# A change to a kernel

A Trainium2 kernel in Tile. Each change is traced through the code before it is run; then its result is given, and at the end why.

## The inputs

From the reference program:

~~~python
D_MODEL = 1024
BATCH = 1
SEQ = 512
DEPTH = 1
D_RNN = D_MODEL
N_RNN_BLOCKS = 16
RNN_BLOCK = D_RNN // N_RNN_BLOCKS
RNN_CONV_W = 4
RNN_CONV_LEFT = 2
RG_C = 8.0
N_DIR = 2
N_HEADS = 8
HEAD_DIM = 64
V_DIM = 2 * HEAD_DIM
ATTN_WIDTH = N_HEADS * V_DIM
QK_WIDTH = N_HEADS * 2 * HEAD_DIM
ROPE_DIM = HEAD_DIM // 4
ROPE_THETA = 500000.0
Q_BLOCK = 128
N_BRANCHES = 2
D_FF = 2816
FFN_CONV_W = 3
FFN_CONV_LEFT = 1
N_MOD = 6
NORM_EPS = 1e-6
IN_SIZES = (D_RNN, D_RNN, QK_WIDTH, QK_WIDTH, ATTN_WIDTH, N_BRANCHES * D_MODEL)
IN_COLS = sum(IN_SIZES)
IN_SPLITS = tuple(int(v) for v in np.cumsum(IN_SIZES)[:-1])
kernel_name = "hybrid_rglru_diffattn_convffn_encoder_block"
_first_inputs = setup_inputs
~~~

The reference program's inputs, by name, type and shape:

~~~text
x: float32 [1, 512, 1024]
c: float32 [1, 1024]
positions: int32 [1, 512]
w_ada: float32 [1, 1024, 6144]
b_ada: float32 [1, 6144]
norm1_g: float32 [1, 1024]
w_in: float32 [1, 1024, 7168]
conv_rnn_w: float32 [1, 4, 1024]
conv_rnn_b: float32 [1, 1024]
w_rg_a: float32 [1, 2, 16, 64, 64]
b_rg_a: float32 [1, 2, 1024]
w_rg_i: float32 [1, 2, 16, 64, 64]
b_rg_i: float32 [1, 2, 1024]
rg_lambda: float32 [1, 2, 1024]
w_rnn_o: float32 [1, 1024, 1024]
lam_q1: float32 [1, 64]
lam_k1: float32 [1, 64]
lam_q2: float32 [1, 64]
lam_k2: float32 [1, 64]
subln_g: float32 [1, 128]
w_attn_o: float32 [1, 1024, 1024]
w_out: float32 [1, 1024, 1024]
norm2_g: float32 [1, 1024]
w_up: float32 [1, 1024, 5632]
conv_ffn_w: float32 [1, 3, 5632]
conv_ffn_b: float32 [1, 5632]
w_down: float32 [1, 2816, 1024]
final_g: float32 [1024]
~~~

## The kernel

This version passes the check below. Parts that the changes do not touch are left out, as marked.

~~~python
import math
from collections import deque
from contextlib import ExitStack
import numpy as np
import concourse.bass as bass
import concourse.tile as tile
from concourse import mybir
F32 = mybir.dt.float32
F32R = mybir.dt.float32r
I32 = mybir.dt.int32
AF = mybir.ActivationFunctionType
ALU = mybir.AluOpType
AX = mybir.AxisListType
P = 128
D = 1024
S = 512
NK = D // P
HEADS = 8
DFF = 2816
NF = DFF // P
EPS = 1e-6
LAM_INIT = 0.8 - 0.6 * math.exp(0.0)
SLOTS = 74
LAG, LAGP = 2, 2
WARM = 6, 2, 4
ADAPS, ADAPS0 = 8, 21
ADA, ADA0, ADAN = 1, 5, 2
FILL = dict(first=48, gate=15, decay=24, scan=18)
STEP = 9, 9
HI, LO = 0, 1
POOL_LOW = tuple(range(31, 60, 3))
SOFT = 2, 2, 1
NORM = 2, 3
LAST = (5,) * 4 + (4,) * 4
UPN = 1
CONV = 2, 2, 2
TRIG = 50
GS = 1, 1, 0, 1
GQ, GK = 1, 0
GBA = tuple(range(8))
FETCH, AHEAD = 4, 2
VEC = {}
_n = 0
for _name, _w in (
    ("c", 8), ("b_ada", 48), ("norm1_g", 8), ("conv_rnn_w", 32), ("conv_rnn_b", 8),
    ("b_rg_a", 16), ("b_rg_i", 16), ("rg_lambda", 16), ("subln_g", 1), ("norm2_g", 8),
    ("conv_ffn_w", 132), ("conv_ffn_b", 44), ("final_g", 8), ("lam_q", 2), ("lam_k", 2),
):
    VEC[_name] = (_n, _w)
    _n += _w
NVEC = _n
CI, CS, CF = 0, 128, 192
NCONST = 194
def build(nc, tc, ctx, a, out, dbg=None):
    V, A, G, T = nc.vector, nc.scalar, nc.gpsimd, nc.tensor
    sub, add, mult = ALU.subtract, ALU.add, ALU.mult
    PSUM = bass.MemoryType.PSUM
    keep = ctx.enter_context(tc.tile_pool(name="keep", bufs=1))
    heap = ctx.enter_context(tc.tile_pool(name="heap", bufs=1))
    wraw = ctx.enter_context(tc.tile_pool(name="wraw", bufs=4))
    wsp = ctx.enter_context(tc.tile_pool(name="wsp", bufs=4))
    tiny = ctx.enter_context(tc.tile_pool(name="tiny", bufs=4))
    pmm = ctx.enter_context(tc.tile_pool(name="pmm", bufs=2, space=PSUM))
    pone = ctx.enter_context(tc.tile_pool(name="pone", bufs=1, space=PSUM))
    psc = ctx.enter_context(tc.tile_pool(name="psc", bufs=2, space=PSUM))
    ctx.enter_context(tc.manual_schedule())
    unused, slot_of = deque(range(SLOTS)), {}
    def H(name, dt=F32):
        n = unused.popleft()
        t = heap.tile([P, S], dt, tag=f"s{n}", name=name)
        slot_of[id(t)] = n, t
        return t
    def free(*tiles):
        for t in tiles:
            if isinstance(t, (list, tuple)):
                free(*t)
            else:
                unused.append(slot_of.pop(id(t))[0])
    def bank(name):
        return pmm.tile([P, S], F32, tag="mm", name=name)
    nbank = [0]
    def bank_any(name):
        nbank[0] += 1
        return bank(name) if nbank[0] % 2 else bank1(name, "pt" if nbank[0] % 4 else "po")
    def bank1(name, tag):
        return pone.tile([P, S], F32, tag=tag, name=name)
    def bank2(name):
        return psc.tile([P, 2, S], F32, tag="sc", name=name)
    def dump(name, ap):
        if dbg is not None and name in dbg:
            nc.sync.dma_start(dbg[name], ap)
    now, tasks = [0], []
    def advance(task):
        n = next(task[1], None)
        if n is None:
            tasks.remove(task)
        else:
            task[0] = now[0] + n
    def spawn(gen, delay=0):
        task = [now[0] + delay, gen]
        tasks.append(task)
        if not delay:
            advance(task)
    def tick(n=1):
        for _ in range(n):
            now[0] += 1
            for task in list(tasks):
                if task[0] <= now[0]:
                    advance(task)
    def until(ready):
        while not ready():
            assert tasks
            tick()
    def low(hi, src, lo, engine=V):
        engine.tensor_tensor(lo, src, hi.bitcast(F32), sub)
    def mm3(ps, w, x, start, stop):
        T.matmul(ps, w[0], x[0], start=start, stop=False)
        T.matmul(ps, w[0], x[1], start=False, stop=False)
        T.matmul(ps, w[1], x[0], start=False, stop=stop)
    on_vector = [False]
    specs, raws, split_, fetched, popped = [], deque(), deque(), [0], [0]
    def load(src, n):
        raw = wraw.tile([P, n], F32, tag="raw", name=f"raw{fetched[0]}")
        nc.sync.dma_start(raw, src)
        return raw
    def fetch(ahead):
        while fetched[0] < min(len(specs), popped[0] + ahead):
            raws.append((load(*specs[fetched[0]]), specs[fetched[0]][1], fetched[0]))
            fetched[0] += 1
    def split_next(delay, first, second):
        raw, n, i = raws.popleft()
        w = []
        split_.append(w)
        def task():
            yield first
            hi = wsp.tile([P, n], F32R, tag="whi", name=f"whi_{i}")
            lo = wsp.tile([P, n], F32R, tag="wlo", name=f"wlo_{i}")
            if on_vector[0]:
                V.tensor_copy(hi, raw)
            else:
                A.copy(hi, raw)
            yield second
            low(hi, raw, lo, G if i in POOL_LOW else V)
            w.extend((hi, lo))
        spawn(task(), delay)
    def block():
        if not split_:
            split_next(0, 1, 1)
        w = split_.popleft()
        until(lambda: w)
        popped[0] += 1
        fetch(FETCH)
        n = 0
        while raws and len(split_) < AHEAD:
            split_next(1 + 4 * n, HI, LO)
            n += 1
        return w
    jobs, finished = deque(), [0]
    def dense(src, x, name, done, nk=NK, bank=bank):
        blocks = [(k, min(8, nk - k)) for k in range(0, nk, 8)]
        specs.extend((src[:, k * P : (k + n) * P], n * P) for k, n in blocks)
        def emit():
            ps = None
            for k0, n in blocks:
                w = block()
                ps = ps or bank(name)
                for k in range(n):
                    hi = w[0][:, k * P : (k + 1) * P]
                    T.matmul(ps, hi, x[k0 + k][0], start=k0 + k == 0, stop=False)
                    T.matmul(ps, hi, x[k0 + k][1], start=False, stop=False)
                    yield 2
                for k in range(n):
                    lo = w[1][:, k * P : (k + 1) * P]
                    T.matmul(ps, lo, x[k0 + k][0], start=False, stop=k0 + k == nk - 1)
                    yield 1
            spawn(done(ps))
        jobs.append(emit)
    def values(src, x, name, done):
        specs.extend((src[:, c * 1024 : c * 1024 + 1024], 1024) for c in range(2))
        def emit():
            ps, w = {}, []
            for t, c in ((0, 0), (2, 0), (0, 1), (1, 0), (1, 1), (2, 1), (3, 0), (3, 1)):
                if c == len(w):
                    w.append(block())
                if t // 2 not in ps:
                    ps[t // 2] = bank(f"{name}{t}")
                o = ps[t // 2][:, (t % 2) * 256 : (t % 2) * 256 + 256]
                for k in range(4):
                    ww = [b[:, k * 256 : k * 256 + 256] for b in w[c]]
                    xs = [b[:, t * P : (t + 1) * P] for b in x[4 * c + k]]
                    mm3(o, xs, ww, c + k == 0, c + k == 4)
                    yield 1.5
                if t % 2 and c:
                    spawn(done(t // 2, ps[t // 2]))
        jobs.append(emit)
    def stream():
        while jobs:
            yield from jobs.popleft()()
            finished[0] += 1
            yield 0
    st, owed, limit = stream(), [0], [1e9]
    def run(n):
        while n > 0 and finished[0] < limit[0]:
            r = next(st)
            n -= r
            owed[0] += r
            while owed[0] >= 3:
                owed[0] -= 3
                tick()
    vec = keep.tile([P, NVEC], F32, name="vec")
    con = keep.tile([P, NCONST], F32, name="con")
    nc.scalar.dma_start(vec, a["vec"])
    x = []
    for k in range(NK):
        t = H(f"x{k}")
        nc.sync.dma_start(t, a["xT"][k])
        x.append(t)
    nc.scalar.dma_start(con, a["const"])
    ident = con[:, CI : CI + P]
    def v(name, j=0, n=1):
        return vec[:, VEC[name][0] + j : VEC[name][0] + j + n]
    ones = keep.tile([P, P], F32, name="ones")
    G.memset(ones, 1.0)
    mod = keep.tile([P, 6, NK], F32, name="mod")
    bada = v("b_ada", 0, 48).rearrange("p (t k) -> p t k", t=6)
    cact = keep.tile([P, NK], F32, name="cact")
    sums_ada = {}
    def ada(g, wait=0, gap=0):
        accs = H(f"ada{g}")
        acc = [accs[:, :256], accs[:, 256:]]
        raws = []
        for c in range(4):
            raws.append(H(f"adaw{g}{c}"))
            nc.sync.dma_start(raws[c], a["w_ada"][g][:, c * S : c * S + S])
        yield wait
        for c, raw in enumerate(raws):
            w = [raw[:, :256], raw[:, 256:]]
            s = [cact[:, 2 * c + i : 2 * c + i + 1] for i in range(2)]
            if c == 0:
                V.tensor_scalar(acc[0], w[0], s[0], None, mult)
                A.activation(acc[1], w[1], AF.Copy, scale=s[1])
            else:
                V.scalar_tensor_tensor(acc[0], w[0], s[0], acc[0], mult, add)
                if c < 3:
                    t = H(f"adat{g}{c}")
                    A.activation(t[:, :256], w[1], AF.Copy, scale=s[1])
                    G.tensor_tensor(acc[1], acc[1], t[:, :256], add)
                    free(t)
                else:
                    V.scalar_tensor_tensor(acc[0], w[1], s[1], acc[0], mult, add)
            free(raw)
            yield gap
        V.tensor_tensor(acc[0], acc[0], acc[1], add)
        sums_ada[g] = accs
    def now_ada(g):
        for _ in ada(g):
            pass
    def ada_end(*groups):
        ps = bank1(f"adaps{groups[0]}", "pt")
        for n, g in enumerate(groups):
            until(lambda: g in sums_ada)
            accs = sums_ada.pop(g)
            for j in range(2):
                o = ps[:, 2 * n + j : 2 * n + j + 1]
                T.matmul(o, accs[:, j * P : (j + 1) * P], ones[:, 0:1], start=True, stop=True)
            free(accs)
        g, n = groups[0], 2 * len(groups)
        if g < 8:
            o, b = mod[:, 0:2, g], bada[:, 0:2, g]
        else:
            f = slice(2 * g, 2 * g + n)
            o, b = mod.rearrange("p t k -> p (t k)")[:, f], v("b_ada", 2 * g, n)
        V.tensor_tensor(o, ps[:, :n], b, add)
    def inverse_rms(ss, n, r, q):
        A.activation(r, ss, AF.Abs_reciprocal_sqrt, scale=1.0 / n)
        newton(ss, n, r, q)
    def newton(ss, n, r, q):
        V.tensor_tensor(q, r, r, mult)
        V.scalar_tensor_tensor(q, q, -0.5 / n, ss, mult, mult)
        V.scalar_tensor_tensor(r, q, 1.5, r, add, mult)
    gl, ga, gb, qk, vs, yab, mg, act, val, xg, xc, parts, gws, sums, squared = ({} for _ in range(15))
    x2 = []
    convs = [0]
    MASK = [(i + 8) % 16 if i < 16 else i for i in range(32)]
    def kept(store, name, scalar=()):
        def done(m):
            def task(ps):
                store[m] = H(f"{name}{m}")
                if m in scalar:
                    A.copy(store[m], ps)
                else:
                    V.tensor_copy(store[m], ps)
                yield
            return task
        return done
    def value(g):
        def task(t, ps):
            hi, lo = H(f"vs{g}{t}h", F32R), H(f"vs{g}{t}l", F32R)
            A.copy(hi, ps)
            yield 1
            low(hi, ps, lo)
            vs[g, t] = [(u, u.rearrange("p (u f) -> p u f", u=2)) for u in (hi, lo)]
        return task
    def rotary(head, j):
        def task(ps):
            nm = f"{head}{j}"
            t, sh = H("rt" + nm), H("rs" + nm)
            V.stream_shuffle(sh, ps, MASK)
            while len(angles) < 3:
                yield 1
            V.tensor_tensor(t, ps, cosT[j], mult)
            G.tensor_tensor(sh, sh, sinT[j], mult)
            yield 2
            G.tensor_tensor(t, t, sh, add)
            yield 2
            own, other = (slice(0, 64), slice(64, 128)), (slice(64, 128), slice(0, 64))
            if j == 0:
                qs = [H(f"qs{head}{c}", F32R) for c in range(2)]
                for c in range(2):
                    A.copy(qs[c][own[c]], t[own[c]])
                yield 1
                for c in range(2):
                    (G if GQ else V).tensor_tensor(qs[c][other[c]], t[own[c]], qs[c][own[c]].bitcast(F32), sub)
                    yield 1
                qk[head] = [qs]
            else:
                kh = [H(f"kh{head}{c}", F32R) for c in range(2)]
                kl = [H(f"kl{head}{c}", F32R) for c in range(2)]
                for c in range(2):
                    A.copy(kh[c][own[c]], t[own[c]])
                yield 1
                for c in range(2):
                    nc.sync.dma_start(kh[c][other[c]].bitcast(F32), kh[c][own[c]].bitcast(F32))
                    (G if GK else V).tensor_tensor(kl[c][own[c]], t[own[c]], kh[c][own[c]].bitcast(F32), sub)
                    yield 2
                for c in range(2):
                    nc.sync.dma_start(kl[c][other[c]].bitcast(F32), kl[c][own[c]].bitcast(F32))
                while head not in qk:
                    yield 1
                qk[head] += [kh, kl]
            free(t, sh)
        return task
    def gated(m):
        def task(ps):
            V.tensor_tensor(ga[m], ps, ga[m], mult)
            yield
        return task
    def merged(m):
        def task(ps):
            V.tensor_tensor(gb[m], ps, gb[m], mult)
            V.tensor_tensor(gb[m], gb[m], ga[m], add)
            yield 1
            if m == 3:
                dump("mg", gb[m])
            hi, lo = H(f"mg{m}h", F32R), H(f"mg{m}l", F32R)
            A.copy(hi, gb[m])
            yield 1
            low(hi, gb[m], lo)
            free(ga[m], gb[m])
            mg[m] = hi, lo
        return task
    def residual(m, t, name, f=slice(0, S), scaled=False):
        def task(ps):
            if name == "ss2" and f.start == 0:
                x[m] = H(f"xx{m}")
                nc.sync.dma_start(x[m], a["xT"][m])
            V.scalar_tensor_tensor(x[m][:, f], ps[:, f], mod[:, t, m : m + 1], x[m][:, f], mult, add)
            if (name, m) not in sums:
                sums[name, m] = H(f"{name}{m}")
            sq = sums[name, m]
            yield 1
            A.activation(sq[:, f], x[m][:, f], AF.Square)
            if scaled:
                xg[m] = H(f"xg{m}")
                A.activation(xg[m], x[m], AF.Copy, scale=v("final_g", m))
            yield 1
            if m == 1:
                V.scalar_tensor_tensor(sums[name, 0][:, f], sq[:, f], D * EPS / P, sums[name, 0][:, f], add, add)
            elif 1 < m < NK - 1:
                (G if m < NK - 2 else V).tensor_tensor(sums[name, 0][:, f], sums[name, 0][:, f], sq[:, f], add)
            if 0 < m < NK - 1 and f.stop == S:
                free(sums.pop((name, m)))
            squared[name, m, f.start] = True
            if f.stop - f.start == S:
                squared[name, m, S // 2] = True
        return task
    def conv(ps, name, w, b, left, order):
        o = H(name)
        A.activation(o, ps, AF.Identity, bias=b, scale=w(left))
        yield 1
        for k in order:
            s = k - left
            to, of = (slice(-s, S), slice(0, S + s)) if s < 0 else (slice(0, S - s), slice(s, S))
            V.scalar_tensor_tensor(o[:, to], ps[:, of], w(k), o[:, to], mult, add)
        return o
    def conv_rnn():
        taps = 0, 1, 3
        def w(m, k):
            return v("conv_rnn_w", 8 * k + m)
        def spans(k):
            s = k - 2
            return (slice(-s, S), slice(0, S + s)) if s < 0 else (slice(0, S - s), slice(s, S))
        def first_tap(m):
            xc[m] = H(f"xc{m}")
            A.activation(xc[m], xr[m], AF.Identity, bias=v("conv_rnn_b", m), scale=w(m, 2))
# ... lines 406 to 432 left out
    def gate_operand(m):
        hi, lo = H(f"xs{m}h", F32R), H(f"xs{m}l", F32R)
        A.copy(hi, xc[m])
        yield 1
        low(hi, xc[m], lo, G if GS[2] and m > 1 else V)
        parts[m] = hi, lo
    def gate_weights(m):
        raw = H(f"gwr{m}")
        nc.sync.dma_start(raw, a["w_rg"][m])
        yield 8
        hi, lo = H(f"gw{m}h", F32R), H(f"gw{m}l", F32R)
        A.copy(hi, raw)
        yield 1
        low(hi, raw, lo, G if GS[3] else V)
        free(raw)
        gws[m] = hi, lo
    def ffn(f, j):
        def task(ps):
            m = f + NF * j
            w = lambda k: v("conv_ffn_w", 44 * k + m)
            t = yield from conv(ps, f"fc{f}{j}", w, v("conv_ffn_b", m), 1, (0, 2))
            if j == 0:
                val[f] = t
                return
            yield 1
            A.activation(t, t, AF.Silu)
            yield 1
            G.tensor_tensor(t, t, val[f], mult)
            yield 2
            hi, lo = H(f"ac{f}h", F32R), H(f"ac{f}l", F32R)
            A.copy(hi, t)
            yield 1
            low(hi, t, lo)
            if f == NF - 1:
                dump("act", t)
            free(t, val[f])
            act[f] = hi, lo
        return task
    def xr7(ps):
        xr.append(ps)
        yield
    def last_down():
        k0 = range(0, NF, 8)
        specs.extend((a["w_down"][NK - 1][:, k * P : min(k + 8, NF) * P], min(8, NF - k) * P) for k in k0)
    yr, rg = kept(gl, "gl"), kept(ga, "ga")
    h2, xr, h = [], [], []
    def jobs_of_head(j):
        dense(a["w_q"][j], h, f"pq{j}", rotary(j, 0))
        dense(a["w_k"][j], h, f"pk{j}", rotary(j, 1))
        if j % 2 == 0:
            values(a["w_v"][j // 2], h, f"v{j // 2}", value(j // 2))
    dense(a["w_xr7"], h, "xr7", xr7, bank=lambda name: bank1(name, "pt"))
    for c in "y0 y1 y2 g0 g1 y3 y4 g2 g3 y5 y6 g4 g5 y7 g6 g7".split():
        m = int(c[1])
        if c[0] == "y":
            dense(a["w_yr"][m], h, f"yr{m}", yr(m))
        else:
            dense(a["w_ga"][m], h, f"ga{m}", rg(m))
    jobs_of_head(0)
    for m in range(NK):
        dense(a["w_rnn_o"][m], yab, f"ro{m}", gated(m), bank=bank_any)
    for j in range(1, HEADS):
        jobs_of_head(j)
    keep_b = kept(gb, "gb", GBA)
    for m in range(NK):
        dense(a["w_gb"][m], h, f"gb{m}", keep_b(m))
    on = {}
    for m in range(NK):
        dense(a["w_attn_o"][m], on, f"ao{m}", merged(m), bank=bank_any)
    for m in range(NK - 2):
        dense(a["w_out"][m], mg, f"op{m}", residual(m, 2, "ss2"), bank=bank_any)
    for f in range(2, NF):
        for j in range(2):
            dense(a["w_up"][f + NF * j], h2, f"up{f}{j}", ffn(f, j), bank=bank_any)
    for m in range(NK - 1):
        dense(a["w_down"][m], act, f"dn{m}", residual(m, 5, "ss3", scaled=True), NF, bank=bank_any)
    last_down()
    sp = keep.tile([P, 16], F32, name="sp")
    nsp = keep.tile([P, 16], F32, name="nsp")
    lp = keep.tile([P, 2], F32, name="lp")
    nlam = keep.tile([P, 1], F32, name="nlam")
    def rates():
        y, z, q = (keep.tile([P, 16], F32, name=f"sp{i}") for i in range(3))
        lam = v("rg_lambda", 0, 16)
        V.tensor_tensor(lp, v("lam_q", 0, 2), v("lam_k", 0, 2), mult)
        ps = bank1("lamps", "po")
        T.matmul(ps[:, 0:2], ones, lp, start=True, stop=True)
        A.activation(y, lam, AF.Abs)
        A.activation(y, y, AF.Exp, scale=-1.0)
# ... lines 522 to 539 left out
    HALVES = (slice(0, 256), slice(256, 512))
    warm = keep.tile([P, 1], F32, name="warm")
    am = keep.tile([P, 2, NK], F32, name="am")
    def warm_up(n):
        for _ in range(n):
            T.matmul(xr[0], zeros[:, :P], zeros, start=True, stop=True)
    zeros = H("zeros", F32R)
    V.memset(zeros.bitcast(F32), 0.0)
    wide = [bank2(f"xrw{m}") for m in range(2)]
# ... lines 549 to 578 left out
    whi = wsp.tile([P, 7 * P], F32R, tag="whi", name="whi0")
    wlo = wsp.tile([P, 7 * P], F32R, tag="wlo", name="wlo0")
# ... lines 581 to 588 left out
    f0, f1 = HALVES
# ... lines 590 to 619 left out
    whi = wsp.tile([P, 7 * P], F32R, tag="whi", name="whi_1")
    A.copy(whi, w1)
    hf = {}
    def scaled_x(k):
        hf[k] = H(f"hf{k}")
        G.tensor_tensor(hf[k], x[k], rstd, mult)
        free(x[k])
    scaled_x(1)
    for k in range(NK):
# ... lines 629 to 633 left out
        for n, (i, j, m, f) in enumerate(passes):
# ... lines 635 to 652 left out
            if n == (ADAPS if k else ADAPS0) and k + 1 < NK:
# ... lines 654 to 659 left out
                wlo = wsp.tile([P, 7 * P], F32R, tag="wlo", name=f"wlo_{k + 1}")
                V.tensor_tensor(wlo, w1, whi.bitcast(F32), sub)
                following = whi, wlo
                if k + 2 < NK:
# ... lines 664 to 666 left out
                    whi = wsp.tile([P, 7 * P], F32R, tag="whi", name=f"whi_{k + 2}")
# ... lines 668 to 678 left out
    def turns():
        posi, ang, n1 = H("posi", I32), H("ang"), H("n1")
        nc.sync.dma_start(posi, a["positions"].broadcast_to([P, S]))
        yield 12
        V.tensor_copy(n1, posi)
        V.tensor_scalar(ang, n1, con[:, CF : CF + 1], None, mult)
        MAGIC = 12582912.0
        c1 = 6.28125
        c2 = float(np.float32(np.round((2 * math.pi - c1) * 2**21) / 2**21))
        c3 = float(np.float32(2 * math.pi - c1 - c2))
        pi_lo = float(np.nextafter(np.float32(math.pi), np.float32(0)))
        for o, turn, shift in ((sinT[1], 0.0, 0.0), (cosT[1], 0.25, 1.0)):
            n2 = o
            yield 4
            V.tensor_scalar(n1, ang, 1.0 / (2 * math.pi), turn, mult, add)
            V.tensor_scalar(n1, n1, MAGIC, MAGIC, add, sub)
            yield 4
            V.scalar_tensor_tensor(n2, n1, -c1, ang, mult, add)
            if shift:
                V.tensor_scalar(n2, n2, float(np.float32(math.pi / 2)), None, add)
            yield 4
            V.scalar_tensor_tensor(n2, n1, -c2, n2, mult, add)
            V.scalar_tensor_tensor(n2, n1, -c3, n2, mult, add)
            V.tensor_scalar(n2, n2, pi_lo, -pi_lo, ALU.min, ALU.max)
            angles.append(o)
        free(posi, ang, n1)
    def turned():
        until(lambda: len(angles) == 2)
        for o in angles:
            A.activation(o, o, AF.Sin)
        def signed():
            yield 3
            V.tensor_scalar(sinT[1], sinT[1], con[:, CF + 1 : CF + 2], None, mult)
            V.tensor_scalar(sinT[0], sinT[1], 0.125, None, mult)
            V.tensor_scalar(cosT[0], cosT[1], 0.125, None, mult)
            angles.append(0)
        spawn(signed())
        dump("cos", cosT[1])
    def gates(b):
        un = []
        def gate(m, d, pri, r, i):
            A.activation(r, pri[:, 0, :], AF.Sigmoid, bias=v("b_rg_a", 8 * d + m))
            A.activation(i, pri[:, 1, :], AF.Sigmoid, bias=v("b_rg_i", 8 * d + m))
            yield 2
            G.tensor_tensor(i, i, xc[m], mult)
            if d:
                free(xc[m])
        for m in (2 * b, 2 * b + 1):
            until(lambda: m in parts and m in gws)
            xs, gw = parts.pop(m), gws.pop(m)
            for d in range(2):
                if m == 0:
                    until(lambda: convs[0] >= (4, 6)[d])
                pri = bank2(f"pri{m}{d}")
                for i, j in ((0, d), (1, 2 + d)):
                    mm3(pri[:, i, :], [t[:, j * P : (j + 1) * P] for t in gw], xs, True, True)
                    tick()
                r, i = H(f"r{m}{d}"), H(f"i{m}{d}")
                spawn(gate(m, d, pri, r, i))
                un.append((m, d, r, i))
                run(FILL["gate"])
            free(xs, gw)
        for m in (2 * b - 4, 2 * b - 3):
            if m >= 0:
                until(lambda: m in ga)
                A.activation(ga[m], ga[m], AF.Sigmoid)
        return un
    def decays(un):
        r = []
        def decay(r_, dec, th):
            V.tensor_tensor(r_, dec, dec, mult)
            V.scalar_tensor_tensor(th, r_, 1.0, th, add, mult)
            yield
        for m, d, r_, i in un:
            c = 8 * d + m
            dec, th = H(f"dec{m}{d}"), H(f"th{m}{d}")
            A.activation(dec, r_, AF.Exp, scale=nsp[:, c : c + 1])
            A.activation(th, r_, AF.Tanh, scale=sp[:, c : c + 1])
            spawn(decay(r_, dec, th), 2)
            r.append((m, d, r_, i, dec, th))
            run(FILL["decay"] / 4)
        return r
    def scans(b, un):
        hd = {}
        def scan(m, d, r, i, dec, th):
            G.tensor_tensor(i, i, th, mult)
            yield 2
            if d == 0:
                V.tensor_tensor_scan(r, dec, i, 0.0, mult, add)
            else:
                V.tensor_tensor_scan(r[:, ::-1], dec[:, ::-1], i[:, ::-1], 0.0, mult, add)
            free(i, dec, th)
            hd[d] = r
            if d == 0:
                return
            other = hd[0]
            yield 1
            (G if GS[0] else V).tensor_tensor(r, r, other, add)
            free(other)
            if m == 3:
                dump("hr", r)
            yield 2 if GS[0] else 1
            V.tensor_tensor(r, r, gl[m], mult)
            free(gl[m])
            yield 1
            hi, lo = H(f"ya{m}h", F32R), H(f"ya{m}l", F32R)
            A.copy(hi, r)
            yield 2
            low(hi, r, lo, G if GS[1] else V)
            free(r)
            yab[m] = hi, lo
        for m in (2 * b, 2 * b + 1):
            until(lambda: m in gl)
            A.activation(gl[m], gl[m], AF.Gelu_apprx_tanh)
        for u in un:
            A.activation(u[5], u[5], AF.Sqrt)
            spawn(scan(*u), 1)
            run(FILL["scan"] / 4)
    spawn(turns(), TRIG)
    spawn(gate_weights(2), 20)
    spawn(gate_weights(3), 24)
    run(FILL["first"])
    un = gates(0)
    on_vector[0] = True
    for b in range(NK // 2):
        un = decays(un)
        for m in (2 * b + 2, 2 * b + 3):
            if m < NK:
                spawn(gate_operand(m), 2 * (m % 2))
        scans(b, un)
        if b == 1:
            turned()
        for m in (2 * b + 4, 2 * b + 5):
            if m < NK:
                spawn(gate_weights(m), 4 + 8 * (m % 2))
        if b + 1 < NK // 2:
            un = gates(b + 1)
    limit[0] = 1 + 16 + 3
    run(1e9)
    on_vector[0] = False
    for m in range(4, NK):
        A.activation(ga[m], ga[m], AF.Sigmoid)
    until(lambda: len(yab) == NK)
    for g in range(8, 16):
        limit[0] += 1
        spawn(ada(g, 8, 1))
        run(1e9)
    until(lambda: len(sums_ada) == 8)
    free([yab[m] for m in range(NK)])
    ada_end(*range(8, 16))
    dump("ma", ga[3])
    oT, wt, po, p = {}, {}, {}, {}
    def softmax(n, head, qt, sc):
        nm = f"{head}{qt}"
        mx = tiny.tile([P, 2], F32, tag="mx", name=f"mx{nm}")
        sm = tiny.tile([P, 2], F32, tag="sm", name=f"sm{nm}")
        V.tensor_reduce(mx, sc, AX.X, ALU.max, negate=True)
# ... lines 836 to 842 left out
        A.activation(e[0], e[0], AF.Copy, scale=sm[:, 0:1])
# ... lines 844 to 847 left out
    def scores(n, head, qt):
        until(lambda: len(qk.get(head, ())) == 3)
        qs, kh, kl = qk[head]
        sc = bank2(f"sc{head}{qt}")
        f = slice(qt * P, (qt + 1) * P)
        for c in range(2):
            T.matmul(sc[:, c, :], qs[c][:, f], kh[c], start=True, stop=False)
            T.matmul(sc[:, c, :], qs[c][:, f], kl[c], start=False, stop=True)
        tick()
        spawn(softmax(n, head, qt, sc))
        if qt == 3:
            free(qk.pop(head))
    def transposed(n, head, qt):
        until(lambda: n in p)
        if qt % 2 == 0:
            wt[head, qt // 2] = [[H(f"wt{n}{head}{qt}{i}", F32R) for i in range(2)] for n in "hl"]
        w = wt[head, qt // 2]
        pt = bank1(f"pt{head}{qt}", "pt")
        src = p.pop(n)
        for k in range(4):
            T.transpose(pt[:, k * P : (k + 1) * P], src[:, k * P : (k + 1) * P], ident)
        free(src)
        f = slice((qt % 2) * P, (qt % 2) * P + P)
        pt = pt.rearrange("p (i u q) -> p i u q", i=2, u=2)
        both = [[t[i].rearrange("p (u q) -> p u q", u=2)[:, :, f] for t in w] for i in range(2)]
        def parted():
            for i in range(2):
                A.copy(both[i][0], pt[:, i])
            yield 1
            for i in range(2):
                low(both[i][0], pt[:, i], both[i][1])
            if qt % 2:
                w.append(True)
        spawn(parted())
    def product(head, half):
        w = wt.pop((head, half))
        until(lambda: len(w) == 3 and (head // 2, 1) in vs)
# ... lines 885 to 895 left out
        if half == 1 or head == HEADS - 1:
            g = f if head == HEADS - 1 else slice(0, S)
            A.copy(oT[head][:, g], po[head][:, g])
        if half == 1:
            if head == 3:
                dump("o", oT[head])
            if head % 2 == 1:
                free([[t for t, _ in vs[head // 2, i]] for i in range(2)])
    squares, heads = {}, range(HEADS)
    def square(j, f):
        sq = H(f"osq{j}{f.start}")
        sqs = [H(f"osqs{j}{f.start}{i}", F32R) for i in "hl"]
        A.activation(sq[:, f], oT[j][:, f], AF.Square)
        A.copy(sqs[0][:, f], sq[:, f])
        yield 2
        V.scalar_tensor_tensor(sqs[1][:, f], sq[:, f], EPS, sqs[0][:, f].bitcast(F32), add, sub)
        free(sq)
        for g in HALVES:
            if f.start <= g.start and g.stop <= f.stop:
                squares[j, g.start] = sqs
    def head_sums(i, js):
        f = HALVES[i]
        for j in js:
            until(lambda: (j, f.start) in squares)
            sqs = squares[j, f.start]
            for c in range(2):
                w = sel[:, 8 * j : 8 * j + 8]
                T.matmul(ssh[:8, i, :256], w, sqs[c][:, f], start=j + c == 0, stop=j + c == HEADS)
            if i or j == HEADS - 1:
                free(sqs)
    def head_rows(i):
        f = HALVES[i]
        inverse_rms(ssh[:8, i, :256], P, rh[:8, f], rhq[:8, f])
        yield 3
        A.copy(rhs[0][:8, f], rh[:8, f])
        yield 1
        V.tensor_tensor(rhs[1][:8, f], rh[:8, f], rhs[0][:8, f].bitcast(F32), sub)
        rows.append(i)
    def normal(j, rb, f):
        if j not in ons:
            ons[j] = H(f"on{j}h", F32R), H(f"on{j}l", F32R)
        V.scalar_tensor_tensor(oT[j][:, f], oT[j][:, f], gsub, rb, mult, mult)
        yield 1
        A.copy(ons[j][0][:, f], oT[j][:, f])
        yield 1
        low(ons[j][0][:, f], oT[j][:, f], ons[j][1][:, f], G if j % 2 else V)
        if f.start:
            free(oT[j])
            on[j] = ons[j]
    rows, ons = [], {}
    def head_norms(i, n):
        f = HALVES[i]
        until(lambda: i in rows)
        for j in heads:
            if j % 4 == 0:
                wide = bank2(f"rb{i}{j}")
            rb = wide[:, j % 2, (j % 4 // 2) * 256 : (j % 4 // 2) * 256 + 256]
            for c in range(2):
                T.matmul(rb, selb[j // 4][:, (j % 4) * P : (j % 4) * P + P], rhs[c][:, f], start=c == 0, stop=c == 1)
            spawn(normal(j, rb, f))
            run(n)
    limit[0] += 7 * 2 + 3 + 8
    steps = [(head, qt) for head in range(HEADS) for qt in range(4)]
    for n in range(len(steps) + LAG + LAGP):
        if n < len(steps):
            scores(n, *steps[n])
        if n == len(steps) - 2:
            gsub = keep.tile([P, 1], F32, name="gsub")
            V.tensor_scalar(gsub, v("subln_g"), 1.0 - LAM_INIT, None, mult)
            sel = H("sel", F32R)
            A.copy(sel[:, : HEADS * HEADS], con[:, CS : CS + HEADS * HEADS])
            selb, selr = [H(f"selb{i}", F32R) for i in range(2)], [H(f"selr{i}") for i in range(2)]
            for i in range(2):
# ... lines 969 to 971 left out
            for t in rhs:
                G.memset(t.bitcast(F32), 0.0)
        if n == len(steps):
            for i in range(2):
                A.copy(selb[i], selr[i])
            free(selr)
            for j in range(HEADS - 1):
                spawn(square(j, slice(0, S)), 1 + 3 * j)
        run(STEP[0] if n < len(steps) else LAST[2 * (n - len(steps))])
        if 0 <= n - LAG < len(steps):
            transposed(n - LAG, *steps[n - LAG])
        if 0 <= n - LAG - LAGP and steps[n - LAG - LAGP][1] % 2 == 1:
            head, qt = steps[n - LAG - LAGP]
            product(head, qt // 2)
            if head == HEADS - 1:
                spawn(square(head, HALVES[qt // 2]), 1)
        if n == len(steps) + 2:
            ssh = bank2("ssh")
            head_sums(0, heads)
            spawn(head_rows(0))
        run(STEP[1] if n < len(steps) else LAST[2 * (n - len(steps)) + 1])
    head_sums(1, heads)
    spawn(head_rows(1))
    head_norms(0, NORM[0])
    head_norms(1, NORM[1])
    run(1e9)
    until(lambda: len(on) == HEADS)
    for m in range(NK):
        A.activation(gb[m], gb[m], AF.Sigmoid)
    free(h, sel, selb, rh, rhq, rhs, cosT, sinT)
    for g in range(16, 20):
        limit[0] += 1
        spawn(ada(g, 8, 1))
        run(1e9)
    limit[0] += 4
    run(1e9)
    until(lambda: len(sums_ada) == 4 and len(mg) == NK)
    free([on[j] for j in range(HEADS)])
    ada_end(*range(16, 20))
    def norm_sum(name, f):
        ss = bank1(f"{name}{f.start}", "po")
        n = f.stop - f.start
        T.matmul(ss[:, :n], ones, sums[name, 0][:, f], start=True, stop=False)
        T.matmul(ss[:, :n], ones, sums[name, NK - 1][:, f], start=False, stop=True)
        return ss[:, :n]
    def in_heap(src, name, r):
        raw = [H(f"{name}r{c}") for c in range(2)]
        for c in range(2):
            nc.sync.dma_start(raw[c], src[:, c * S : c * S + S])
        yield 8
        for c in range(2):
            hi, lo = H(f"{name}{c}h", F32R), H(f"{name}{c}l", F32R)
            A.copy(hi, raw[c])
            yield 2
            low(hi, raw[c], lo)
            free(raw[c])
            r.append((hi, lo))
            yield 2
    def part(r, k):
        f = slice(k % 4 * P, k % 4 * P + P)
        return [t[:, f] for t in r[k // 4]]
    V.scalar_tensor_tensor(am[:, 1, :], mod[:, 4, :], 1.0, v("norm2_g", 0, 8), add, mult)
    wo, wu = [[], []], [[], [], [], []]
    for i in range(2):
        spawn(in_heap(a["w_out"][NK - 2 + i], f"wo{i}", wo[i]), 8 + 8 * i)
    for i, m in enumerate((0, NF, 1, NF + 1)):
        spawn(in_heap(a["w_up"][m], f"wu{i}", wu[i]), 24 + 8 * i)
    limit[0] += NK - 2
    run(1e9)
    po = bank2("op67")
    h2 += [[H(f"h2{k}{i}", F32R) for i in "hl"] for k in range(NK)]
    done2 = {}
    def normed(f, ss):
        n = f.stop - f.start
        rstd, q = H(f"rn2{f.start}"), H(f"qn2{f.start}")
        inverse_rms(ss, D, rstd[:, :n], q[:, :n])
        free(q)
        yield 3
        t = {}
        for k in range(NK + 2):
            if k < NK:
                t[k] = H(f"h2f{k}{f.start}")
                (G if k % 3 == 2 else V).tensor_tensor(t[k][:, :n], x[k][:, f], rstd[:, :n], mult)
            if 1 <= k <= NK:
                u = t[k - 1][:, :n]
                A.activation(u, u, AF.Identity, bias=mod[:, 3, k - 1 : k], scale=am[:, 1, k - 1 : k])
                A.copy(h2[k - 1][0][:, f], u)
            if k >= 2:
                low(h2[k - 2][0][:, f], t[k - 2][:, :n], h2[k - 2][1][:, f])
                free(t[k - 2])
                done2[f.start, k - 2] = True
            yield 1
        free(rstd)
    def half(i, f):
        until(lambda: len(wo[i]) == 2)
        for k in range(NK):
            mm3(po[:, i, f], part(wo[i], k), [u[:, f] for u in mg[k]], k == 0, k == NK - 1)
            if k % 2:
                tick()
        spawn(residual(NK - 2 + i, 2, "ss2", f)(po[:, i, :]))
    half(0, f0)
    half(1, f0)
    half(0, f1)
    until(lambda: ("ss2", 7, f0.start) in squared)
    spawn(normed(f0, norm_sum("ss2", f0)))
    half(1, f1)
    free(wo, [mg[k] for k in range(NK)])
    pu = [bank2(f"up{i}") for i in range(2)]
    for f in HALVES:
        for k in range(NK):
            until(lambda: (f.start, k) in done2)
            for i in range(4):
                until(lambda: len(wu[i]) == 2)
                mm3(pu[i // 2][:, i % 2, f], part(wu[i], k), [u[:, f] for u in h2[k]], k == 0, k == NK - 1)
                if i % 2:
                    tick()
            if (f.start, k) == (0, UPN):
                until(lambda: ("ss2", 7, f1.start) in squared)
                spawn(normed(f1, norm_sum("ss2", f1)))
    free(wu, [sums.pop(("ss2", m)) for m in (0, NK - 1)])
    dump("x1", x[3])
    for i in range(4):
        spawn(ffn(i // 2, i % 2)(pu[i // 2][:, i % 2, :]), 3 * i)
    for g in range(20, 24):
        limit[0] += 2
        spawn(ada(g, 8, 1))
        run(1e9)
    limit[0] += 2 * (NF - 2) - 8
    run(1e9)
    until(lambda: len(act) == NF and len(sums_ada) == 4)
    ada_end(*range(20, 24))
    free(h2)
    limit[0] += NK - 1
    run(1e9)
    m = NK - 1
    xg[m] = H(f"xg{m}")
    wd, pd = [], bank2("dn7")
    for i, f in enumerate(HALVES):
        for k in range(NF):
            if k // 8 == len(wd):
                wd.append(block())
            w = [t[:, (k % 8) * P : (k % 8) * P + P] for t in wd[k // 8]]
            mm3(pd[:, i, f], w, [u[:, f] for u in act[k]], k == 0, k == NF - 1)
            if k % 2:
                tick()
        V.scalar_tensor_tensor(x[m][:, f], pd[:, i, f], mod[:, 5, m : m + 1], x[m][:, f], mult, add)
        if i == 0:
            sums["ss3", m] = H(f"ss3{m}")
        A.activation(sums["ss3", m][:, f], x[m][:, f], AF.Square)
        until(lambda: ("ss3", m - 1, f1.start) in squared)
        A.activation(xg[m][:, f], x[m][:, f], AF.Copy, scale=v("final_g", m))
        r, q = H(f"rn3{i}"), H(f"qn3{i}")
        inverse_rms(norm_sum("ss3", f), D, r[:, :256], q[:, :256])
        for j in range(NK):
            (G if j % 3 == 2 else V).tensor_tensor(xg[j][:, f], xg[j][:, f], r[:, :256], mult)
            (nc.sync, nc.scalar)[j % 2].dma_start(out[j][:, f], xg[j][:, f])
def layouts(inputs):
    f = {k: np.asarray(b) for k, b in inputs.items()}
    def tiles(w, n=P, n0=0, count=NK):
        w = w[:, n0 : n0 + n * count].reshape(-1, P, count, n)
        return np.ascontiguousarray(w.transpose(2, 1, 0, 3)).reshape(count, P, -1)
# ... lines 1133 to 1137 left out
    r["w_xr7"] = tiles(w, P, 7 * P, 1)[0]
    for i, n in enumerate(("w_yr", "w_q", "w_k")):
        r[n] = tiles(w, P, D * (i + 1))
    r["w_v"] = tiles(w, 256, 4 * D, 4)
    r["w_ga"], r["w_gb"] = tiles(w, P, 5 * D), tiles(w, P, 6 * D)
    w = f["w_ada"][0]
    first = np.concatenate([w[:, :D].reshape(D, NK, P), w[:, D : 2 * D].reshape(D, NK, P)], 2).reshape(D, 2 * D)
    r["w_ada"] = np.concatenate([tiles(first, 256), tiles(w, 256, 2 * D, 16)])
    for n in ("w_rnn_o", "w_attn_o", "w_out", "w_down"):
        r[n] = tiles(f[n][0])
    r["w_up"] = tiles(f["w_up"][0], P, 0, 2 * NF)
    rg = np.zeros((NK, P, 4, P), np.float32)
    for j, n in enumerate(("w_rg_a", "w_rg_i")):
        b = f[n][0].reshape(2, NK, 2, 64, 64)
        for e in range(2):
            s = slice(64 * e, 64 * e + 64)
            rg[:, s, 2 * j : 2 * j + 2, s] = b[:, :, e].transpose(1, 2, 0, 3)
    r["w_rg"] = rg.reshape(NK, P, 4 * P)
    cols = []
    for n, (_, width) in VEC.items():
# ... lines 1158 to 1161 left out
        else:
            t = f[n].reshape(width, P)
        cols.append(t.T)
    r["vec"] = np.ascontiguousarray(np.concatenate(cols, 1))
    con = np.zeros((P, NCONST), np.float32)
# ... lines 1167 to 1179 left out
def program(arrays, dbg=None):
    import concourse.bacc as bacc
    nc = bacc.Bacc("TRN2", target_bir_lowering=False, num_devices=1)
    a = {
        n: nc.dram_tensor(f"in_{n}", b.shape, mybir.dt.from_np(b.dtype), kind="ExternalInput").ap()
        for n, b in arrays.items()
    }
    out = nc.dram_tensor("out_0_dram", (NK, P, S), F32, kind="ExternalOutput").ap()
    d = None
    if dbg:
        d = {n: nc.dram_tensor(f"dbg_{n}", (P, S), F32, kind="ExternalOutput").ap() for n in dbg}
    with tile.TileContext(nc) as tc, ExitStack() as ctx:
        build(nc, tc, ctx, a, out, d)
    return nc
def kernel(**inputs):
    from concourse.bass_utils import run_bass_kernel_spmd
    arrays = layouts(inputs)
    nc = program(arrays)
    r = run_bass_kernel_spmd(nc, [{f"in_{n}": b for n, b in arrays.items()}], core_ids=[0])
    return np.ascontiguousarray(r.results[0]["out_0_dram"].reshape(D, S).T)[None]
~~~

## The check

Each version is built for the chip and then run in the instruction-level simulator with its race detector on. The run must end, and the outputs must be finite and agree with the reference within bounds. A version can fail by a data race, a semaphore race, a deadlock, NaN or inf, wrong values, a read of memory that it has not written, or a refusal by the build. The simulator fills memory that was never written with NaN and refuses most reads of bytes that still belong to an earlier tile. Tile gives a tile its slot at its first write; tiles of one tag take their slots in the order in which the code first writes them, while other ready work may be reordered; a deadlock over slots is found when the kernel is built.

## Change 1, to the kernel above

~~~diff
--- before.py
+++ after.py
@@ -33,6 +33,7 @@
 NORM = 2, 3
 LAST = (5,) * 4 + (4,) * 4
 UPN = 1
+WO, WU, SSK = 8, 20, 4
 CONV = 2, 2, 2
 TRIG = 50
 GS = 1, 1, 0, 1
@@ -165,6 +166,8 @@
                 w = block()
                 ps = ps or bank(name)
                 for k in range(n):
+                    if isinstance(x, dict):
+                        until(lambda: k0 + k in x)
                     hi = w[0][:, k * P : (k + 1) * P]
                     T.matmul(ps, hi, x[k0 + k][0], start=k0 + k == 0, stop=False)
                     T.matmul(ps, hi, x[k0 + k][1], start=False, stop=False)
@@ -818,7 +821,6 @@
     on_vector[0] = False
     for m in range(4, NK):
         A.activation(ga[m], ga[m], AF.Sigmoid)
-    until(lambda: len(yab) == NK)
     for g in range(8, 16):
         limit[0] += 1
         spawn(ada(g, 8, 1))
@@ -947,9 +949,7 @@
         f = HALVES[i]
         until(lambda: i in rows)
         for j in heads:
-            if j % 4 == 0:
-                wide = bank2(f"rb{i}{j}")
-            rb = wide[:, j % 2, (j % 4 // 2) * 256 : (j % 4 // 2) * 256 + 256]
+            rb = bank1(f"rb{i}{j}", "pt" if j % 2 else "po")[:, :256]
             for c in range(2):
                 T.matmul(rb, selb[j // 4][:, (j % 4) * P : (j % 4) * P + P], rhs[c][:, f], start=c == 0, stop=c == 1)
             spawn(normal(j, rb, f))
@@ -995,9 +995,10 @@
     head_norms(0, NORM[0])
     head_norms(1, NORM[1])
     run(1e9)
-    until(lambda: len(on) == HEADS)
     for m in range(NK):
         A.activation(gb[m], gb[m], AF.Sigmoid)
+    run(12)
+    until(lambda: len(on) == HEADS)
     free(h, sel, selb, rh, rhq, rhs, cosT, sinT)
     for g in range(16, 20):
         limit[0] += 1
@@ -1005,9 +1006,6 @@
         run(1e9)
     limit[0] += 4
     run(1e9)
-    until(lambda: len(sums_ada) == 4 and len(mg) == NK)
-    free([on[j] for j in range(HEADS)])
-    ada_end(*range(16, 20))
     def norm_sum(name, f):
         ss = bank1(f"{name}{f.start}", "po")
         n = f.stop - f.start
@@ -1030,15 +1028,19 @@
     def part(r, k):
         f = slice(k % 4 * P, k % 4 * P + P)
         return [t[:, f] for t in r[k // 4]]
-    V.scalar_tensor_tensor(am[:, 1, :], mod[:, 4, :], 1.0, v("norm2_g", 0, 8), add, mult)
     wo, wu = [[], []], [[], [], [], []]
     for i in range(2):
-        spawn(in_heap(a["w_out"][NK - 2 + i], f"wo{i}", wo[i]), 8 + 8 * i)
+        spawn(in_heap(a["w_out"][NK - 2 + i], f"wo{i}", wo[i]), WO + 8 * i)
     for i, m in enumerate((0, NF, 1, NF + 1)):
-        spawn(in_heap(a["w_up"][m], f"wu{i}", wu[i]), 24 + 8 * i)
+        spawn(in_heap(a["w_up"][m], f"wu{i}", wu[i]), WU + 8 * i)
     limit[0] += NK - 2
+    run(30)
+    free([on[j] for j in heads])
+    ada_end(*range(16, 20))
+    V.scalar_tensor_tensor(am[:, 1, :], mod[:, 4, :], 1.0, v("norm2_g", 0, 8), add, mult)
+    A.activation(warm, ones[:, 0:1], AF.Abs_reciprocal_sqrt)
     run(1e9)
-    po = bank2("op67")
+    po = [bank(f"op{m}") for m in (6, 7)]
     h2 += [[H(f"h2{k}{i}", F32R) for i in "hl"] for k in range(NK)]
     done2 = {}
     def normed(f, ss):
@@ -1062,18 +1064,21 @@
                 done2[f.start, k - 2] = True
             yield 1
         free(rstd)
-    def half(i, f):
+    def half(i, f, between=None):
         until(lambda: len(wo[i]) == 2)
         for k in range(NK):
-            mm3(po[:, i, f], part(wo[i], k), [u[:, f] for u in mg[k]], k == 0, k == NK - 1)
+            if k == SSK and between:
+                between()
+            mm3(po[i][:, f], part(wo[i], k), [u[:, f] for u in mg[k]], k == 0, k == NK - 1)
             if k % 2:
                 tick()
-        spawn(residual(NK - 2 + i, 2, "ss2", f)(po[:, i, :]))
+        spawn(residual(NK - 2 + i, 2, "ss2", f)(po[i]))
+    def first_norm():
+        until(lambda: ("ss2", 7, f0.start) in squared)
+        spawn(normed(f0, norm_sum("ss2", f0)))
     half(0, f0)
     half(1, f0)
-    half(0, f1)
-    until(lambda: ("ss2", 7, f0.start) in squared)
-    spawn(normed(f0, norm_sum("ss2", f0)))
+    half(0, f1, first_norm)
     half(1, f1)
     free(wo, [mg[k] for k in range(NK)])
     pu = [bank2(f"up{i}") for i in range(2)]
@@ -1098,23 +1103,24 @@
         run(1e9)
     limit[0] += 2 * (NF - 2) - 8
     run(1e9)
-    until(lambda: len(act) == NF and len(sums_ada) == 4)
+    limit[0] += NK - 1
+    run(30)
     ada_end(*range(20, 24))
+    until(lambda: len(act) == NF)
     free(h2)
-    limit[0] += NK - 1
     run(1e9)
     m = NK - 1
     xg[m] = H(f"xg{m}")
-    wd, pd = [], bank2("dn7")
+    wd, pd = [], [bank("dn70"), bank("dn71")]
     for i, f in enumerate(HALVES):
         for k in range(NF):
             if k // 8 == len(wd):
                 wd.append(block())
             w = [t[:, (k % 8) * P : (k % 8) * P + P] for t in wd[k // 8]]
-            mm3(pd[:, i, f], w, [u[:, f] for u in act[k]], k == 0, k == NF - 1)
+            mm3(pd[i][:, f], w, [u[:, f] for u in act[k]], k == 0, k == NF - 1)
             if k % 2:
                 tick()
-        V.scalar_tensor_tensor(x[m][:, f], pd[:, i, f], mod[:, 5, m : m + 1], x[m][:, f], mult, add)
+        V.scalar_tensor_tensor(x[m][:, f], pd[i][:, f], mod[:, 5, m : m + 1], x[m][:, f], mult, add)
         if i == 0:
             sums["ss3", m] = H(f"ss3{m}")
         A.activation(sums["ss3", m][:, f], x[m][:, f], AF.Square)
~~~

### Trace

1. The hunks, in order.
 - Constants `WO, WU, SSK = 8, 20, 4`.
 - `dense.emit`: for a dict `x` (`yab`, `on`, `mg`, `act`), an `until` before each k.
 - `until(len(yab) == NK)` is removed.
 - `head_norms`: `rb` moves from tag "sc" to "pt"/"po", one bank each.
 - `run(12)` is added, and `until(len(on))` follows the sigmoids.
 - The wait on `sums_ada`/`mg`, `free(on)`, `ada_end(16..19)` and the `am` write move behind `run(30)` inside the w_out jobs. A warm activation is added.
 - `po` becomes two "mm" banks. `half` takes `between`, and `first_norm` is called at k = 4.
 - The tail: `limit += 7` and `run(30)` come before `ada_end(20..23)`, then the wait on `act`. `pd` becomes two "mm" banks.

2. Can the new `until` in `dense` read a stale k or re-enter the stream? The lambda is evaluated at once, so k is current. `tick` advances tasks only, and no printed task calls `run`. `block()` has already called `until` from inside the stream. Extra ticks let pending splits be emitted, but only AHEAD = 2 are outstanding beside the current one, against four "whi"/"wlo" buffers. Closed.

3. Does removing the `yab` wait break the scans? Before `limit = 20`, FILL gives 48 + 240 + 96 + 72 = 456 units. The twenty jobs need 17·24 + 48 + 48 = 504. About 48 units, or 16 ticks, remain, while a scan task needs about 9. The per-k test covers any late one. `free(yab)` still comes after all eight jobs. Closed.

4. `rb`: j = 0 takes "po", j = 1 "pt", j = 2 "po" again, with one buffer each. Is the old tile's last reader emitted before the next first write? `spawn(normal(...))` with delay 0 runs at once to `V.scalar_tensor_tensor(oT..., rb, ...)`, the only read of `rb`. Earlier holders: `product` copies `po[head]` inline, though its body is partly left out. The last `parted` is spawned at n = 33, and its `low` comes one tick later, with LAST runs in between. The gb jobs use `bank`, tag "mm". Each `rb` has its own bank, so `start` on c = 0 clears no other open group. Closed.

5. `run(12)` follows `run(1e9)`, which stopped at `finished == limit`, so it emits nothing. `on` is still complete before `free(h, sel, ...)`. Harmless.

6. Now `ada_end(*range(16, 20))` after `run(30)`. Its wait on `sums_ada` is repeated inside as `until(lambda: g in sums_ada)`. The reads of `on` ended with the eight attn_o jobs, so `free(on)` is safe. Heap: on 16, mg 16, four sums, a few ada and `in_heap` tiles and one or two residual tiles come to well below 74. `am` needs only `mod[:, 4]`, flat columns 32..39, which groups 16..19 write. The w_out residuals read `mod[:, 2]`, written by groups 8..15. The data is in order.

7. Which PSUM bank does it use, and is it free? `ps = bank1(f"adaps{groups[0]}", "pt")`, and `pone` has bufs=1. `bank_any` counts: rnn_o takes nbank 1..8, attn_o 9..16, so op0 is 17 (odd, "mm") and op1 is 18. 18 % 2 = 0 and 18 % 4 = 2, so op1 takes `bank1(name, "pt")`.

8. How far does `run(30)` go? The stream stands at the `yield 0` after attn_o 7. Op0 yields 8·2 + 8·1 = 24. Then 6 units remain, and op1 yields 2, 2, 2. Ticks inside `until` do not count against n. So op1 has been given its bank and has emitted the hi matmuls for k = 0, 1, 2, with `start` at k = 0. Five hi pairs, eight lo matmuls (the last with `stop`) and the residual's read are still to be emitted.

9. `ada_end` then emits `T.matmul(o, accs..., ones[:, 0:1], start=True, stop=True)` into a new "pt" tile. The only "pt" slot belongs to op1, whose release depends on all its accessors: k = 3..7, the lo pass and `V.scalar_tensor_tensor(x[m], ps, ...)`. Those come only in the following `run(1e9)`, behind the ada matmul on TensorE. The ada matmul waits for op1's release, and op1's matmuls wait behind it on the same queue. The Trainium skill page on TensorE states that matmuls start and complete in program order. That is a cycle.

10. Could reordering escape it? No data edge joins op1's remainder to `ada_end`, so a scheduler that moved the ready op1 matmuls ahead would get through. The kernel enters `tc.manual_schedule()` and is written in explicit emission order, with readers emitted before the next holder of a tag. That points to code order being kept, but the printed lines do not prove it. Left-out lines in `product`, `rates` or the prologue could shift nbank only by calling `bank_any`; none is printed there.

11. `first_norm`: inside half(0, f1), `norm_sum` takes "po". Op3 (nbank 20) was the last "po" job and has been read; op5 (22) was "pt". `until(("ss2", 7, 0) in squared)` is met by the residual already spawned for op7. `sums["ss2", 0][:, f0]` has its m = 6 addition earlier. The group left open is in op6's own "mm" bank. Within op6, `start` for f1 clears bits only after the f0 group is complete. Heap: mg 16, x 8, sums 3, wo 8, wu 16, h2 16, rstd 1 and three temporaries make 71 of 74. Closed.

12. The second `ada_end`: up jobs take nbank 23..62, so dn0 is 63, odd, "mm". `run(30)` stays inside dn0, which costs 66 units, so no residual yet reads `mod[:, 5]`. The "pt" tile is clear once the ffn readers are emitted: up jobs 58 and 62 hold "pt", and `conv` reads within a tick of the spawn, during the ten ticks of `run(30)`. `h2` is freed after all up matmuls. Heap before that: 16 + 8 + 4 + 44 + 2 = 74, as before the change. Closed.

13. `pd`: dn5 (68) is "po" and dn6 (69) is "mm"; dn6's read is emitted at its spawn. Two "mm" buffers serve dn70 and dn71. `norm_sum` takes "po", whose earlier reader is emitted. Closed. The warm activation reads `ones`, which is written, and writes `warm`, with legal operands.

14. Weighing: the one place that does not close is step 9, where "pt" is requested while op1 holds its only slot with its accumulation half emitted. The expected first failure is a slot deadlock found at build. The remaining doubt is whether the builder may move op1's matmuls forward. No wrong data or unwritten read was found elsewhere.

Verdict before the run: it deadlocks (chance of passing: 17 in 100).

### Result

The version deadlocked.

~~~text
DeadlockException: Deadlock detected!
Tile adaps16_5533 (needed by I-5534, InstMatmult from kernel.py::268) is waiting for a slot of tag 'pt' of pool 'pone' (bufs=1); all of that tag's slots are held by op1_5522.
Tile raw72_5624 (needed by I-5625, InstDMACopy from kernel.py::125) is waiting for a slot of tag 'raw' of pool 'wraw' (bufs=4); all of that tag's slots are held by raw68_5440, raw69_5477, raw70_5520, raw71_5575.
If the tiles on a line above must be live at the same time, raise bufs= for their tag or give some of them another tag.
  line 1203, in kernel: nc = program(arrays)
  line 1197, in program: with tile.TileContext(nc) as tc, ExitStack() as ctx:
~~~

## Trying a fix

Step 9 of the trace already found this fault: `adaps16_5533` is its `ada_end(*range(16, 20))` tile, and `op1_5522` is the half-emitted job holding the one "pt" buffer. The `raw72_5624` line only follows, since stalled matmuls keep `raw68_5440` to `raw71_5575` held.

~~~diff
--- before.py
+++ after.py
@@ -260,5 +260,5 @@
             pass
     def ada_end(*groups):
-        ps = bank1(f"adaps{groups[0]}", "pt")
+        ps = bank1(f"adaps{groups[0]}", "po" if groups[0] == 16 else "pt")
         for n, g in enumerate(groups):
             until(lambda: g in sums_ada)
~~~

The last "po" holder before op1 is attn_o 7, count 16, whose only read is emitted at its spawn. The next, op3 at count 20, begins after `ada_end` has read its sums. The other `ada_end` calls keep "pt", and adaps20 falls inside dn0, in "mm". Emission order and heap counts stay unchanged. The remaining risk is a later fault that this deadlock hid, such as a race or a wrong value. Chance of passing: 88 in 100.

The patched version passed the check.

The run confirms that "po" is free at that point and that no later check fails, in the simulator and not on a chip. The patch cures the fault and keeps every line of the change. It gives up a little slack in "po": op3's first write now follows the read of the ada sums. `run(24)` in place of that `run(30)` would end before op1, but was not run.

## Why change 1 failed

The code's rule decides it: for a tag with one slot (bufs=1) none of the holder's remaining accesses may stand behind the first write of that tag's next tile. Emitting all of them before that write is a sure way to keep it. `bank1` and the "pt"/"po" tags of `pone` set that limit. Before the change, `ada_end` came ahead of any w_out job, when the last "pt" holder, the attn_o job with count 14 (m = 5), had been read.

On a chip. The build stops while the instructions are being ordered, so no program exists and nothing reaches a chip.

The trace in hindsight. The verdict was right. Steps 7 to 9 decided it; recounted, 17 and 18, 24 + 6 units, five hi pairs and eight lo matmuls hold. False in step 3: "About 48 units, or 16 ticks, remain". `run` takes whole yields and so overshoots; counted yield by yield over the printed calls, 27 units, or nine ticks, remain. The per-k `until` closes the step anyway. False in step 1: the wait on `sums_ada` and `mg` is deleted, not moved; the `until` inside `ada_end` and the per-k `until` stand in for it. Step 10's doubt, whether op1's matmuls could move ahead, is settled by the message: they did not. Step 4 leaned on the partly left-out `product`, step 7 on no unseen `bank_any` call; the message agrees with op1 holding "pt". The places in steps 11 to 13 ran in the patched version, which passed.

To carry over. When a tile's first write is moved into the middle of a partly run job stream, work out which tag the job left open holds at that unit. Where the new tile takes the same tag and no other slot of it is free, check that none of the job's remaining accesses stands behind the new write.
